# A change to a kernel

A Trainium2 kernel in raw Bass. Each change is traced through the code before it is run; then its result is given, and at the end why.

## The inputs

From the reference program:

~~~python
D_MODEL = 1024
BATCH = 1
SEQ = 256
DEPTH = 1
N_FOX_HEADS = 8
FOX_HEAD_DIM = 64
FOX_WIDTH = N_FOX_HEADS * FOX_HEAD_DIM
N_DIFF_HEADS = 4
DIFF_QK_DIM = 64
DIFF_V_DIM = 2 * DIFF_QK_DIM
DIFF_QK_WIDTH = N_DIFF_HEADS * 2 * DIFF_QK_DIM
DIFF_WIDTH = N_DIFF_HEADS * DIFF_V_DIM
MIX_WIDTH = FOX_WIDTH + DIFF_WIDTH
IN_SIZES = (FOX_WIDTH, FOX_WIDTH, FOX_WIDTH, N_FOX_HEADS,
            DIFF_QK_WIDTH, DIFF_QK_WIDTH, DIFF_WIDTH)
IN_WIDTH = sum(IN_SIZES)
IN_SPLITS = tuple(int(v) for v in np.cumsum(IN_SIZES)[:-1])
ROPE_THETA = 500000.0
ROPE_DIM = DIFF_QK_DIM // 4
D_FF = 2816
FFN_RESIDUAL_WEIGHT = 0.5
Q_BLOCK = 128
RMS_EPS = 1e-6
HG_HEADS = 8
HG_DK = 128
HG_DV = 128
HG_WIDTH = HG_HEADS * HG_DK
HG_CHUNK = 64
AT_HEADS = 8
AT_DH = 128
AT_WIDTH = AT_HEADS * AT_DH
MOBA_BLOCK = 256
MOBA_TOPK = 3
Q_CHUNK = 16
REL_BUCKETS = 32
REL_MAX_DIST = 128
D_FF_2 = -(-8 * D_MODEL // (3 * 256)) * 256
N_BRANCH = 2
NORM_EPS = 1e-6
IN_COLS = sum(IN_SIZES_2)
def setup_inputs(seed=0):
    out = dict(first_inputs(seed))
    for name, value in second_inputs(seed + 1).items():
        if name != "x":
            out[name + "_2"] = value
    return out
def setup_inputs(seed=0):
    import zlib
    import numpy as np
    out = dict(_drawn_inputs(seed))
    spreads = {}
    factors = {'ffn1_post_g': 3.858,
     'mix_post_g': 3.547,
     'fox_forget_b': 8.0,
     'diff_lambda_q1': 8.0,
     'diff_subln_g': 4.626,
     'ffn2_pre_g': 5.476,
     'ffn2_post_g': 7.928,
     'attn_norm_g_2': 5.625,
     'hg_out_norm_g_2': 8.0,
     'q_norm_g_2': 8.0,
     'k_norm_g_2': 8.0,
     'rel_bias_table_2': 5.003,
     'ffn_norm_g_2': 5.363}
    for name, (base, spread) in spreads.items():
        noise = np.random.default_rng([zlib.crc32(name.encode()), seed]).standard_normal(out[name].shape)
        drawn = base * np.exp(spread * noise) if base else spread * noise
        out[name] = __import__('jax').numpy.asarray(drawn.astype(out[name].dtype))
    for name, factor in factors.items():
        out[name] = (out[name] * factor).astype(out[name].dtype)
    return out
~~~

## The kernel

This version passes the check below. Parts that the changes do not touch are left out, as marked.

~~~python
from contextlib import ExitStack
import numpy as np
import concourse.bass as bass
from concourse import mybir
F32 = mybir.dt.float32
F32R = mybir.dt.float32r
BF16 = mybir.dt.bfloat16
U8 = mybir.dt.uint8
ALU = mybir.AluOpType
ACT = mybir.ActivationFunctionType
AX = mybir.AxisListType.X
P = 128
S = 256
TT = S // P
D = 1024
KT = D // P
# ... lines 17 to 19 left out
BLK = 512
RING = 3
PIECE = 2048
# ... lines 23 to 33 left out
FQ, FK, FV, DQ, DK, DV, MIX = (512 * n for n in range(7))
# ... lines 35 to 39 left out
N_WIN = N_FFN1 + FFN_PIECES
N_WOUT = N_WIN + 12
N_FFN2 = N_WOUT + 4
N_WIN2 = N_FFN2 + FFN_PIECES
# ... lines 44 to 49 left out
TURN_AFTER = {T_WOUT: N_WOUT, T_WOUT2: N_WAT}
# ... lines 51 to 53 left out
C_ID, C_TRI, C_ONES, C_MASK, C_COS, C_SIN, C_SAME = 0, 128, 256, 384, 512, 528, 544
C_END = 608
HG_FIRST, HG_LEAD, MOBA_FIRST = 24, 3, 56
HG_STEPS = (8, 6, 6)
HG_PIECES = 8
MOBA_Q_SQUARES = [44, 48]
WIN_GROUPS = [1, 0]
# ... lines 61 to 67 stand in the diff
HALF = 64
QX, QY, QZ, QN = 0, 48, 80, 96
HG_BANK_USES = TT * (1 + N_RADIX)
R_LAM, R_FB, R_END = 0, 256, 264
G_TURN, G_QG, G_KG, G_GAM, G_END = 0, 72, 73, 74, 90
def constants():
    c = np.zeros((P, C_END), np.float32)
# ... lines 75 to 97 left out
def per(ap, m):
    n = ap.shape[1]
    return ap.rearrange("p (k o) -> p k o", o=1).to_broadcast([ap.shape[0], n, m])
def build(nc, x_d, wg_d, wu_d, wd_d, win_d, wout_d, win2_d, whg_d, wat_d, wout2_d,
          fixed_d, rows_d, post_d, bias_parts_d, level_d, out_d, row_d, skew_d):
    with ExitStack() as ctx:
# ... lines 104 to 112 left out
        raw = sb("raw", [P, RING, PIECE])
        whi = sb("whi", [P, RING, PIECE], F32R)
        wlo = sb("wlo", [P, RING, PIECE], F32R)
# ... lines 116 to 123 left out
        proj = sb("proj", [P, TT, PROJ])
# ... lines 125 to 153 left out
        den = sb("den", [P, 4])
        rden = sb("rden", [P, 12])
# ... lines 156 to 173 left out
        def heads(ap, n):
            return ap.rearrange("p (h n) -> p h n", h=n)
# ... lines 176 to 180 left out
        raw_in = [sem(f"raw_in{s}") for s in range(RING)]
        hi_ready, lo_ready, piece_used = sem("hi_ready"), sem("lo_ready"), sem("piece_used")
# ... lines 183 to 206 left out
        rden_ready, ratio_ready, mixed = sem("rden_ready"), sem("ratio_ready"), sem("mixed")
# ... lines 208 to 210 left out
        pT_full, pT_a, pT_d, pv_done, o_out = sem("pT_full"), sem("pT_a"), sem("pT_d"), sem("pv_done"), sem("o_out")
# ... lines 212 to 221 left out
        for f in (N_FFN1, N_FFN2, N_FFN3):
            EXTRA[f + FFN_PIECES - 1] = 0
        for n in (N_WIN, N_FFN2, N_WIN2, N_FFN3):
            EXTRA[n], EXTRA[n + 1] = 1, 2
        extra_hi = [proj_rounded[:, 0, TOEP:TOEP + PIECE], proj_rounded[:, 0, 4096:4096 + PIECE],
                    proj_rounded[:, 1, 4096:4096 + PIECE]]
        extra_lo = [proj_rounded[:, 1, TOEP:TOEP + PIECE], proj_rounded[:, 0, 4096 + PIECE:4096 + 2 * PIECE],
                    proj_rounded[:, 1, 4096 + PIECE:4096 + 2 * PIECE]]
        def split_weights(k):
# ... lines 231 to 236 stand in the diff
                former -= RING
            return former
        block = ctx.enter_context(nc.Block())
        def landed(k, r):
            return 32 * (k // RING + (1 if k % RING == 2 else 0)) + 32 * r
        turned = acc[:, 1, :, :]
        def pair(p):
# ... lines 244 to 253 left out
            return score_banks(p)[:, h, S:S + P] if p < 8 else early(p)[:, h * P:(h + 1) * P]
        def late_both(p):
            return score_banks(p)[:, :, 0:S] if p < 8 else heads(late(p), 2)
        def early_both(p):
            return score_banks(p)[:, :, S:S + P] if p < 8 else heads(early(p), 2)
        def o_place(p, h, t):
            return gu[:, 1 - t, 0:P]
        def fox_place(p):
# ... lines 262 to 268 stand in the diff
            return (acc[:, 0, :, :], tp)[b]
        def total(m, t, b):
            return wout_banks(b)[:, t, :] if m == 1 else acc[:, t, b, :]
        def laid(p, h0):
            q = 4 * h0 + 4 + sum(MOBA_BEHIND) * (p % 4)
            out = []
            for n in MOBA_BEHIND if p % 4 < 3 else MOBA_LAST:
# ... lines 276 to 288 left out
        def win_place(b, t):
            if b < 3:
                return proj[:, t, DQ + b * BLK:DQ + (b + 1) * BLK]
# ... lines 292 to 294 left out
        fox_q, fox_k = (heads(proj[:, t, FOX_TURNED:FOX_TURNED + 4 * S], 4) for t in range(TT))
# ... lines 296 to 298 left out
        decay_parts = heads(decay_words.bitcast(BF16), 3)
        aug_words = [heads(proj[:, t, FOX_AUG:FOX_AUG + 4 * P], 4) for t in range(TT)]
        aug_q, aug_k = (heads(proj[:, t, FOX_AUG:FOX_AUG + 4 * P].bitcast(BF16), 4) for t in range(TT))
# ... lines 302 to 317 left out
        def turned_place(u, t, h):
            if u in (T_WHG, T_WOUT2):
                return [heads(proj_rounded[:, t, col + h * BLK:col + (h + 1) * BLK], 4) for col in (HF, HG)]
# ... lines 321 to 337 left out
        for name in ("pre0", "post0", "pre1", "diff", "post1", "pre2", "post2", "pre3", "moba_q", "moba_k", "hg",
# ... lines 339 to 341 left out
            elif name in ("moba_q", "moba_k"):
# ... lines 343 to 359 left out
        ACC_AFTER = [N_WIN, N_FFN2, N_WIN2, N_FFN3, N_END]
# ... lines 361 to 379 left out
            return attnT[:, 1, 4 * t:4 * t + 4, :].rearrange("p h n -> p (h n)")
        def product_n(r, t):
            return TT * (r + 1) + t + 1
        def decayed(t):
            return proj[:, t, AV:AV + D]
        def in_blocks(ap, m):
            return ap.rearrange("p (h b n) -> p h b n", h=16, n=4 * m)
# ... lines 387 to 398 stand in the diff
            def gate_or_up(w, k, r, c):
                dst = raw[:, k % RING, :].rearrange("p (k n) -> p k n", k=KT)
                load(k, r, [(dst[:, 4 * a:4 * a + 4, :],
                             w.rearrange("(k p) n -> p k n", p=P)[:, 4 * a:4 * a + 4, bass.ds(c * FC, FC)])
                            for a in range(2)])
            def down(f, k, r, c):
                dst = raw[:, k % RING, :].rearrange("p (k n) -> p k n", k=2)
                load(k, r, [(dst[:, w, :], wd_d[f][bass.ds(c * FC + w * P, P), :]) for w in range(2)])
            def x_part(t, h):
                sp.dma_start(x[:, t, h * BLK:(h + 1) * BLK], x_d[t * P:(t + 1) * P, h * BLK:(h + 1) * BLK])\
                  .then_inc(x_in[2 * t + h], 16)
            def half_piece(j, a):
                dst = raw[:, j, :].rearrange("p (k n) -> p k n", k=4)
                for w, m in enumerate((wg_d[0], wu_d[0])):
                    sp.dma_start(dst[:, 2 * a:2 * a + 2, w * FC:(w + 1) * FC],
# ... lines 414 to 424 left out
            def ffn(f, n0):
# ... lines 426 to 431 left out
                if f == 0:
                    sp.dma_start(fixed[:, G_END + P:], fixed_d[:, G_END + P:]).then_inc(fixed_in, 16)
                gate_or_up(wu_d[f], n0 + 3, 0, 1)
                down(f, n0 + 4, 0, 0)
                with sp.Fori(2, NC - 1) as c:
# ... lines 437 to 444 left out
            def wide(w, k, r, col, j):
                dst = raw[:, k % RING, :].rearrange("p (k n) -> p k n", k=4)
                src = w.rearrange("(k p) n -> p k n", p=P)
                load(k, r, [(dst[:, 2 * a:2 * a + 2, :], src[:, 4 * j + 2 * a:4 * j + 2 * a + 2, bass.ds(col, BLK)])
# ... lines 449 to 456 left out
            def post_gain(m):
                if m:
                    sp.wait_ge(x_half, 2 * TT * m)
                else:
                    sp.wait_ge(dve_setup, 1)
                sp.dma_start(post[:, :], post_d[m:m + 1, :].to_broadcast([P, D])).then_inc(post_in, 16)
# ... lines 463 to 469 left out
            two_blocks(wout_d, N_WOUT, [(0, 1), (1, 1), (0, 0), (1, 0)])
            ffn(1, N_FFN2)
# ... lines 472 to 477 left out
            with sp.Fori(2, 6) as i:
# ... lines 479 to 483 left out
            for t in range(TT):
                for b in range(2):
                    for c in range(2 if t and b else 1):
                        sp.wait_ge(x_half, bank_n(4, t, b) + c)
                        at = slice(b * BLK + c * S, b * BLK + (c + 1) * S) if t and b else slice(b * BLK, (b + 1) * BLK)
                        sp.dma_start(out_d[t * P:(t + 1) * P, at], x[:, t, at]).then_inc(out_in, 16)
            sp.wait_ge(out_in, 16 * (2 * TT + 1))
        @block.tensor
        def _(pe):
            def three(out, hi, lo, w_hi, w_lo, start, stop, after_first=None):
                pe.matmul(out, hi, w_hi, start=start, stop=False)
                if after_first is not None:
                    after_first()
                pe.matmul(out, hi, w_lo, start=False, stop=False)
                return pe.matmul(out, lo, w_hi, start=False, stop=stop)
            def half(k, r, banks, j, t, u=None, tiles=range(4), first_j=0, after_first=None):
                if t == 0 and tiles[0] == 0:
                    pe.wait_ge(lo_ready, k + 1 + 3 * r)
                w_hi, w_lo = (w.rearrange("p (k n) -> p k n", k=4) for w in split_weights(k))
                for a in tiles:
                    hi, lo = stationary(u, t, j, a)
                    mm = three(banks[:, t, :], hi, lo,
                               w_hi[:, a, :], w_lo[:, a, :], start=j == first_j and a == 0, stop=j != first_j and a == 3,
# ... lines 507 to 527 left out
            def turn_by_rows(banks, a, src):
                for n in range(2):
                    at = slice(64 * n, 64 * n + 64)
# ... lines 531 to 553 left out
            def first_block():
# ... lines 555 to 568 left out
                def product(j, t, a, rests=None):
                    w_hi, w_lo = (w.rearrange("p (k n) -> p k n", k=4)[:, a, :] for w in split_weights(j))
                    hi, lo = (place[:, a, :] for place in turned_place(u, t, j))
                    pe.matmul(gu[:, t, :], hi, w_hi, start=j == 0 and a == 0, stop=False)
                    pe.matmul(gu[:, t, :], lo, w_hi, start=False, stop=False)
                    if rests is not None:
                        pe.wait_ge(*rests)
                    return pe.matmul(gu[:, t, :], hi, w_lo, start=False, stop=j == 1 and a == 3)
# ... lines 577 to 597 left out
                pe.wait_ge(hi_ready, 1)
                product(0, 0, 3, rests=(lo_ready, 1))
# ... lines 600 to 607 left out
                pe.wait_ge(hi_ready, 2)
                product(1, 0, 2, rests=(lo_ready, 2))
# ... lines 610 to 634 left out
            def ffn(f, n0, u_next):
# ... lines 636 to 652 left out
                def features(k, r, banks):
                    pe.wait_ge(lo_ready if k != n0 + 2 else hi_ready, k + 1 + 3 * r)
                    w_hi, w_lo = (w.rearrange("p (k n) -> p k n", k=KT) for w in split_weights(k))
# ... lines 656 to 659 left out
                    if k == n0 + 2:
                        pe.wait_ge(lo_ready, k + 1)
# ... lines 662 to 666 left out
                def down(k, r, hT, first, t, ends=False):
                    if t == 0:
                        pe.wait_ge(lo_ready, k + 1 + 3 * r)
                    w_hi, w_lo = (w.rearrange("p (k n) -> p k n", k=2) for w in split_weights(k))
# ... lines 671 to 677 left out
                def last_down(k, t):
                    if t == 0:
                        pe.wait_ge(lo_ready, k + 1)
                    w_hi, w_lo = (w.rearrange("p (k n) -> p k n", k=2) for w in split_weights(k))
# ... lines 682 to 783 left out
            def turn_weights(p):
# ... lines 785 to 791 left out
                if pair(p)[0] == 0:
# ... lines 793 to 797 left out
                    pe.wait_ge(rden_ready, p + 1)
# ... lines 799 to 810 left out
            def values(p):
# ... lines 812 to 814 left out
                if kind == 0:
# ... lines 816 to 827 left out
                    mm.then_inc(pv_done, 1)
# ... lines 829 to 841 left out
                mm.then_inc(pv_done, 1)
# ... lines 843 to 845 left out
            def diff_and_fox():
# ... lines 847 to 881 left out
                for p in range(4, 8):
# ... lines 883 to 896 left out
                    products(FOX_BEHIND[p][1])
# ... lines 898 to 908 left out
            def two_heads(n):
# ... lines 910 to 913 left out
                elif n == 7:
                    pe.wait_ge(rstd_row, 3)
                elif n:
                    pe.wait_ge(head_sum, 2 * n - 4)
                pe.wait_ge(lo_ready, k + 1)
                w_hi, w_lo = (w.rearrange("p (k n) -> p k n", k=KT) for w in split_weights(k))
                for a in range(2):
                    for i in range(KT):
                        both = act_in[:, i, :, :].rearrange("p a n -> p (a n)")
                        pe.matmul(banks[:, a, :], w_hi[:, i, a * P:(a + 1) * P], both, start=i == 0, stop=False)
                for a in range(2):
                    for i in range(KT):
                        mm = pe.matmul(banks[:, a, 0:S], w_lo[:, i, a * P:(a + 1) * P], act_in[:, i, 0, :],
                                       start=False, stop=i == KT - 1)
                    mm.then_inc(piece_used if a else head_full, 1)
            def hg_diagonal(t):
# ... lines 930 to 933 left out
                for h in range(8):
                    for a in range(2):
                        at = slice(a * HALF, (a + 1) * HALF)
# ... lines 937 to 939 left out
            def hg_four(r, t):
# ... lines 941 to 943 left out
                for h in range(8):
                    for a in range(2):
                        at = slice(a * HALF, (a + 1) * HALF)
# ... lines 947 to 1018 left out
            half(N_WOUT + 1, 0, wout_banks(1), 1, 0, tiles=[2, 3], first_j=1)
            half(N_WOUT + 1, 0, wout_banks(1), 1, 1, first_j=1)
            pe.wait_ge(fox_lo_ready, 3)
            half(N_WOUT + 2, 0, wout_banks(0), 0, 0, tiles=[0, 1, 2], first_j=1)
            pe.wait_ge(fox_lo_ready, 4)
            half(N_WOUT + 2, 0, wout_banks(0), 0, 0, tiles=[3], first_j=1).then_inc(acc_bank, 1)
            half(N_WOUT + 3, 0, wout_banks(1), 0, 0, first_j=1).then_inc(acc_bank, 1)
            half(N_WOUT + 2, 0, wout_banks(0), 0, 1, first_j=1)
            half(N_WOUT + 3, 0, wout_banks(1), 0, 1, tiles=[0], first_j=1)
            turn_x_half(T_FFN2, 0)
            half(N_WOUT + 3, 0, wout_banks(1), 0, 1, tiles=[1], first_j=1)
            turn_x_half(T_FFN2, 1)
            half(N_WOUT + 3, 0, wout_banks(1), 0, 1, tiles=[2, 3], first_j=1)
            start_block(T_FFN2, N_FFN2, gu)
            ffn(1, N_FFN2, T_WIN2)
# ... lines 1034 to 1109 left out
            start_block(T_FFN3, N_FFN3, gu)
            ffn(2, N_FFN3, None)
        @block.scalar
        def _(act):
            def hi(k, r=0):
                act.wait_ge(raw_in[k % RING], landed(k, r))
                if isinstance(r, int) and k >= RING and k not in EXTRA:
# ... lines 1117 to 1123 stand in the diff
                for i in which:
                    f = turn_n(u) + i
                    act.wait_ge(turn_scaled, scaled_n(f))
                    act.activation(turned_place(u, *FILLS[u][i])[0], heads(tmp[:, f % 2, :], 4), ACT.Copy)\
                       .then_inc(act_hi_ready, 1)
            def x_sums(m, t):
                if m:
# ... lines 1131 to 1143 left out
            def norms_between(m, u, n1):
# ... lines 1145 to 1147 left out
                if u in (T_WIN, T_WIN2):
                    hi(n1 + 2)
# ... lines 1150 to 1155 left out
                if u in (T_FFN2, T_FFN3):
                    hi(n1 + 2)
# ... lines 1158 to 1162 left out
            def ffn(f, n0, n1):
# ... lines 1164 to 1176 left out
                def hidden(c, a):
                    act.wait_ge(h_ready, h0 + 2 * c + 1 + a)
                    act.activation(hT_hi[:, a, :], hid[:, a, :], ACT.Copy).then_inc(hT_hi_ready, 1)
# ... lines 1180 to 1190 left out
                act.activation(row, turned_rstd, ACT.Copy).then_inc(rstd_row, 1)
                act.wait_ge(hT_full, 3 * f + 1)
                act.activation(hT_hi[:, :, :], turned_hid, ACT.Copy).then_inc(hT_hi_ready, 1)
# ... lines 1194 to 1212 left out
                if n1 is not None:
                    hi(n1)
                edge_silu(last - 2, NC - 1, 1)
                for t in range(TT):
                    if t and n1 is not None:
                        hi(n1 + 1)
                    act.wait_ge(hT_full, 3 * f + 2 + t)
                    act.activation(last_hT(act_hi, t), heads(gu[:, t, 0:S], 2), ACT.Copy).then_inc(hT_hi_ready, 1)
            def evac(g, used, dst):
                act.wait_ge(piece_used, used)
                src = block_banks(g)[:, 0, :]
                act.activation(dst, heads(src, 8) if len(dst.shape) == 3 else src, ACT.Copy, scale=rstd[:, 0:1])\
# ... lines 1225 to 1230 left out
            def next_hi(n0, g0, h):
                if h % 2:
                    hi(n0 + h // 2 + RING)
            def after(n0, g0, h):
                block_out(n0, g0, h)
                next_hi(n0, g0, h)
            def q_out(p):
                kind, i = pair(p)
                act.wait_ge(qkT_full, p + 1)
                if kind == 1:
                    act.activation(q_sb[:, 0, :], turned[:, 0, 0:S], ACT.Copy, scale=FOX_SCALE).then_inc(qT_ready, 1)
                elif kind == 0:
                    act.activation(fox_q[:, i, :], turned[:, 0, 0:S], ACT.Copy, scale=FOX_SCALE).then_inc(qT_ready, 1)
                else:
                    act.activation(q_sb[:, :, :], heads(turned[:, 0, :], 2), ACT.Copy,
                                   scale=cols[:, G_QG:G_QG + 1]).then_inc(qT_ready, 1)
            def exps(p):
                act.wait_ge(nmax_ready, p + 1)
                if p:
                    act.wait_ge(pT_full, p)
                    act.wait_ge(rden_ready, p)
                src = logits(p)
                if pair(p)[0]:
                    n = 4 * (p % 2)
                    for r, part in enumerate((late_half, early_half)):
                        cols = slice(S, 3 * P) if r else slice(0, S)
                        for h in range(2):
                            at = 2 * r + h
                            ins = act.activation(e_sb[:, h, cols], part(p, h) if p < 8 else src[:, h, cols], ACT.Exp,
                                                 bias=nmx[:, n + at:n + at + 1], accum_out=den[:, at:at + 1])
# ... lines 1261 to 1263 left out
                for h in range(2):
                    act.activation(e_sb[:, h, 0:S], late_half(p, h), ACT.Exp, bias=nmx[:, n + h:n + h + 1],
                                   accum_out=den[:, h:h + 1])
                    last = act.activation(e_sb[:, h, S:3 * P], early_half(p, h), ACT.Exp,
                                          bias=nmx[:, n + 2 + h:n + 3 + h], accum_out=den[:, 2 + h:3 + h])
                last.then_inc(exp_done, 1)
            def fox_hi(p):
                act.wait_ge(o_out, p + 1)
                act.activation(heads(act_hi[:, p - 4, :], 2), fox_scaled(p), ACT.Copy).then_inc(fox_hi_ready, 1)
            def weights_out(p):
                act.wait_ge(pT_full, p + 1)
                if p:
                    act.wait_ge(pv_done, p)
                n = (4 * P, S, 3 * P)[pair(p)[0]]
                to = pT_sb if pair(p)[0] else fox_pT
                act.activation(to[:, 0, 0:n], turned[:, 0, 0:n], ACT.Copy).then_inc(pT_a, 1)
            def diff_and_fox():
                def first_out(p):
                    n = 6 * (p % 2)
                    act.wait_ge(pv_done, p + 1)
                    act.wait_ge(rden_ready, p + 1)
                    act.activation(proj[:, 0, MIX + BLK + p * P:MIX + BLK + (p + 1) * P], o_place(p, 0, 0), ACT.Copy,
                                   scale=rden[:, n + 2:n + 3]).then_inc(o_first, 1)
                def squares(i):
                    act.wait_ge(o_out, i + 1)
                    act.wait_ge(o_first, i + 1)
                    for t in range(TT):
                        src = proj[:, t, MIX + BLK + i * P:MIX + BLK + (i + 1) * P]
# ... lines 1292 to 1295 left out
                next_hi(N_WIN, 0, 11)
# ... lines 1297 to 1301 left out
                next_hi(N_WIN, 0, 13)
# ... lines 1303 to 1307 left out
                next_hi(N_WIN, 0, 15)
# ... lines 1309 to 1314 left out
                next_hi(N_WIN, 0, 17)
# ... lines 1316 to 1321 left out
                next_hi(N_WIN, 0, 19)
                squares(3)
                q_out(5)
                exps(4)
                next_hi(N_WIN, 0, 21)
                fills(T_WOUT, 0)
                block_out(N_WIN, 0, 23)
# ... lines 1329 to 1342 stand in the diff
                act.activation(attn_hi(p - 8), heads(gu[:, 0, :], 2), ACT.Copy).then_inc(attn_hi_ready, 1)
            def attention_between(p0, n0, g0, h0):
                block_out(n0, g0, h0 - 1)
                q_out(p0)
                next_hi(n0, g0, h0 - 1)
                for p in range(p0, p0 + 4):
                    here = [halves(q) for q in laid(p, h0)]
# ... lines 1350 to 1352 left out
                    if p < p0 + 3:
                        next_hi(n0, g0, first)
                    block_out(n0, g0, last)
                    weights_out(p)
                    if p == p0 + 3:
                        next_hi(n0, g0, first)
                    next_hi(n0, g0, last)
                    for h in here[1]:
                        block_out(n0, g0, h)
                        if p < p0 + 3:
                            next_hi(n0, g0, h)
# ... lines 1364 to 1371 left out
            def first_hi(j, a, n):
                cut = slice(a * BLK, (a + n) * BLK)
                act.wait_ge(part_in[2 * j + a // 2], 32)
                act.activation(split_weights(j)[0][:, cut], raw[:, j, cut], ACT.Copy)\
                   .then_inc(hi_ready if a + n == 4 else part_hi, 1)
            def first_turned(i, *tiles):
                for a in tiles:
# ... lines 1379 to 1382 left out
                    ins = act.activation(first_place(i, a)[0], first_bank(i, a), ACT.Copy, scale=first_gain(i, a))
                    ins.then_inc(act_hi_ready if a == 3 else tile_hi, 1)
            def row_from_bank():
                act.wait_ge(row_product, 1)
                act.activation(proj[0:8, 0, 0:S], gu[0:8, 1, 0:S], ACT.Copy).then_inc(row_copied, 1)
            def first_setup():
# ... lines 1389 to 1392 left out
                act.activation(fgw_split[:, :, 0, :], fgw[:, :, :], ACT.Copy).then_inc(act_setup, 1)
# ... lines 1394 to 1434 left out
            hi(N_FFN2)
            hi(N_FFN2 + 1)
            norms_between(1, T_FFN2, N_FFN2)
            ffn(1, N_FFN2, N_WIN2)
# ... lines 1439 to 1445 left out
            act.activation(head_row, tp[:, 0, 0:S], ACT.Copy).then_inc(rstd_row, 1)
            for n in range(HG_PIECES):
                hi(N_WIN2 + 7 + n)
                if n < 4:
                    for i in (2 * n, 2 * n + 1):
                        z = heads(head_sums_at[:, i % 2, :], 2)
# ... lines 1452 to 1465 left out
            def spread(r, t):
# ... lines 1467 to 1471 left out
                for i, at in ((1, QY), (0, QX), (2, QZ)):
                    n = (3 - i) * m
                    place = hg_queries(t)[:, :, at:at + n * HALF // (4 * m)].rearrange("p h (b n) -> p h b n", n=n)
                    ins = act.activation(place[:, :, :, 0:m], q[:, :, :, (i + 1) * m:(i + 2) * m], ACT.Copy)
# ... lines 1476 to 1491 left out
            def unpack(t):
                act.wait_ge(hg_copied, product_n(N_RADIX - 1, t))
                for a in range(2):
                    at = slice(a * HALF, (a + 1) * HALF)
                    ins = act.activation(attnT[at, 2 * t, :, at], heads(packed(t)[at, :], 8), ACT.Copy)
# ... lines 1497 to 1499 left out
            for t in range(TT):
                act.activation(attnT[0:HALF, 2 * t, :, HALF:P], heads(acc[t * HALF:(t + 1) * HALF, 0, 0, :], 8), ACT.Copy)\
# ... lines 1502 to 1511 left out
            act.activation(attnT[:, 1, :, :], heads(acc[:, 0, :, :].rearrange("p b n -> p (b n)"), 8), ACT.Copy)\
# ... lines 1513 to 1530 left out
            for h in left:
                next_hi(N_WIN2, 6, h)
# ... lines 1533 to 1554 left out
        def _(pool):
            steps = [0]
            def link(ins):
                steps[0] += 1
                ins.then_inc(pool_step, 1)
                pool.wait_ge(pool_step, steps[0])
            def norm(name, tile=None):
                for m, t, col, n, inv in norms:
# ... lines 1563 to 1573 left out
                    link(pool.tensor_scalar(ms[:, 0:n], sums[:, col:col + n], inv, EPS, ALU.mult, ALU.add))
# ... lines 1575 to 1589 left out
            link(pool.memset(mhalf[:, :], -0.5))
# ... lines 1591 to 1597 left out
            link(pool.memset(aug_q, -1.0))
            link(pool.memset(aug_k, 1.0))
# ... lines 1600 to 1603 left out
            for t in range(TT):
                qk = proj[:, t, DQ:DQ + D].rearrange("p (g n) -> p g n", g=16)
# ... lines 1606 to 1612 left out
                link(pool.tensor_tensor(part[3], x1, s, ALU.mult))
                pool.tensor_tensor(x1, part[0], part[1], ALU.subtract)
                link(pool.tensor_tensor(x2, part[2], part[3], ALU.add))
# ... lines 1616 to 1619 left out
            for n in range(2):
                link(pool.tensor_copy(decay_parts[:, n, :], whole))
                link(pool.tensor_tensor(decay_rest[n], whole, decay_parts[:, n, :], ALU.subtract))
                whole = decay_rest[n]
            link(pool.tensor_copy(decay_parts[:, 2, :], whole))
# ... lines 1625 to 1641 left out
            for t in range(TT):
                for r in range(N_RADIX):
# ... lines 1644 to 1646 left out
                    link(pool.tensor_tensor(end[:, :, 1:2], f[:, :, 2:3], f[:, :, 3:4], ALU.mult))
                    link(pool.tensor_tensor(end[:, :, 0:1], f[:, :, 1:2], end[:, :, 1:2], ALU.mult))
                    ins = pool.tensor_tensor(whole, f[:, :, 0:1], end[:, :, 0:1], ALU.mult)
                    if r < N_RADIX - 1:
                        link(ins)
# ... lines 1652 to 1659 left out
            for t in range(TT):
                v = heads(proj[:, t, AK:AK + D], 8)
                ins = pool.tensor_tensor(v, v, per(rstd[:, 42 + 8 * t:50 + 8 * t], P), ALU.mult)
# ... lines 1663 to 1665 left out
            for t in range(TT):
                pool.dma_start(heads(proj[:, t, HI:HI + D], 8),
# ... lines 1668 to 1672 left out
        @block.vector
        def _(dve):
            steps = [0]
            def link(ins):
                steps[0] += 1
                ins.then_inc(dve_step, 1)
                dve.wait_ge(dve_step, steps[0])
# ... lines 1680 to 1692 stand in the diff
                dve.wait_ge(turn_full, f + 1)
                if f >= 2:
                    dve.wait_ge(act_lo_ready, f - 1)
                at = G_TURN + 8 * u + 4 * FILLS[u][i][1]
                dve.tensor_tensor(heads(tmp[:, f % 2, :], 4), heads(fill_bank(u, i), 4),
                                  per(cols[:, at:at + 4], P), ALU.mult).then_inc(turn_scaled, 1)
            def fill_rest(u, i):
                f = turn_n(u) + i
                dve.wait_ge(act_hi_ready, f + 1)
                hi, rest = turned_place(u, *FILLS[u][i])
                dve.tensor_tensor(rest, heads(tmp[:, f % 2, :], 4), hi.bitcast(F32), ALU.subtract)\
                   .then_inc(act_lo_ready, 1)
            def fills(u, *which):
                for first in which[::2]:
                    for i in (first, first + 1):
                        fill_scaled(u, i)
                    for i in (first, first + 1):
                        fill_rest(u, i)
            def fill_by_halves(u, *which):
                for i in which:
                    fill_scaled(u, i)
                    fill_rest(u, i)
# ... lines 1715 to 1734 left out
                                             op0=ALU.mult, op1=ALU.add).then_inc(x_half, 1)
            def residual(j, t, b):
                await_bank(dve, j, t, b)
                dve.tensor_tensor(columns(x, t, b), columns(x, t, b), acc[:, t, b, :], ALU.add).then_inc(x_half, 1)
            def norms_between(m, u, n1):
                if m == 3:
                    residual(m, 0, 0)
# ... lines 1742 to 1753 stand in the diff
                    residual(m, 1, 1)
                else:
                    gained(m, 1, 0)
                    fill_scaled(u, 1)
                    mean(m, 1)
                    gained(m, 1, 1)
                    fill_rest(u, 1)
                    postnorm(m, 1)
                fill_by_halves(u, 2, 3)
                lo(n1 + 2)
            def ffn(f, n0, n1):
# ... lines 1765 to 1788 left out
                def hidden(c, a):
                    dve.wait_ge(hT_hi_ready, t0 + 2 * c + a)
                    dve.tensor_tensor(hT_lo[:, a, :], hid[:, a, :], hT_hi[:, a, :].bitcast(F32), ALU.subtract).then_inc(hT_lo_ready, 1)
                product(0, 0)
                product(0, 1)
                lo(n0 + 3)
                lo(n0 + 4)
# ... lines 1796 to 1798 left out
                dve.tensor_tensor(hT_lo[:, :, :], turned_hid, hT_hi[:, :, :].bitcast(F32), ALU.subtract)                   .then_inc(hT_lo_ready, 1)
                if f == 0:
                    first_setup()
                lo(n0 + 5)
                for a in range(2):
                    up_parts(n0 + 3, 0, 1, a)
                lo(n0 + 6)
                for a in range(2):
                    hidden(1, a)
                lo(n0 + 7)
                with dve.Fori(2, NC - 1) as c:
                    for a in range(2):
                        gate_parts(n0 + 5, c - 2, c, a)
                    lo(n0 + 8, c - 2)
                    lo(n0 + 9, c - 2)
# ... lines 1814 to 1817 left out
                    lo(n0 + 10, c - 2)
                lo(n0 + 3 * NC - 1)
                product(NC - 1, 0)
                if n1 is not None:
                    lo(n1)
                product(NC - 1, 1)
                for t in range(TT):
                    dve.wait_ge(hT_hi_ready, t0 + 2 * NC - 2 + t)
                    dve.tensor_tensor(last_hT(act_lo, t), heads(gu[:, t, 0:S], 2), last_hT(act_hi, t).bitcast(F32),
                                      ALU.subtract).then_inc(hT_lo_ready, 1)
            def evac(g, used, dst):
                dve.wait_ge(piece_used, used)
                src = block_banks(g)[:, 1, :]
                dve.tensor_scalar(dst, heads(src, 8) if len(dst.shape) == 3 else src, rstd[:, 1:2], None, ALU.mult)\
# ... lines 1832 to 1837 left out
            def next_lo(n0, g0, h):
                j = h // 2
                if h % 2:
                    lo(n0 + j + RING)
# ... lines 1842 to 1844 left out
            def k_out(p):
# ... lines 1846 to 1849 left out
                elif kind == 0:
                    dve.tensor_copy(fox_k[:, i, :], turned[:, 1, 0:S]).then_inc(kT_ready, 1)
                else:
                    dve.tensor_scalar(k_sb[:, :, :], heads(turned[:, 1, :], 2), cols[:, G_KG:G_KG + 1], None, ALU.mult)\
                       .then_inc(kT_ready, 1)
            def maxima(p):
                dve.wait_ge(scores_done, p + 1)
                lt, el = late_both(p), early_both(p)
                if p >= 8:
                    if p >= 10:
                        dve.wait_ge(exp_done, p - 1)
                    i, dst = p - 8, logits(p)
                    b = [heads(proj[:, t, HI + i * S:HI + (i + 1) * S], 2) for t in range(TT)]
                    for t in range(TT):
                        dve.scalar_tensor_tensor(out=dst[:, :, t * P:(t + 1) * P], in0=lt[:, :, t * P:(t + 1) * P],
                                                 scalar=MOBA_SCALE, in1=b[t], op0=ALU.mult, op1=ALU.add)
                    dve.scalar_tensor_tensor(out=dst[:, :, S:3 * P], in0=el, scalar=MOBA_SCALE, in1=b[1],
                                             op0=ALU.mult, op1=ALU.add).then_inc(logits_ready, 1)
                    dve.wait_ge(logits_ready, i + 1)
                    lt, el = dst[:, :, 0:S], dst[:, :, S:3 * P]
# ... lines 1870 to 1876 left out
            def weights_out(p):
                dve.wait_ge(pT_full, p + 1)
                if p:
                    dve.wait_ge(pv_done, p)
# ... lines 1881 to 1885 left out
            def late_reciprocals(p):
                n = 6 * (p % 2)
                dve.wait_ge(late_exp, mixed_n(p) + 1)
                dve.reciprocal(rden[:, n:n + 2], den[:, 0:2]).then_inc(late_rden, 1)
                dve.wait_ge(late_rden, mixed_n(p) + 1)
            def normed_weights(p):
                n = 6 * (p % 2)
                late_reciprocals(p)
                for h in range(2):
                    e = e_sb[:, h, 0:S]
                    ins = dve.tensor_scalar(e, e, rden[:, n + h:n + h + 1], None, ALU.mult)
                ins.then_inc(mixed, 1)
                dve.wait_ge(exp_done, p + 1)
                dve.reciprocal(rden[:, n + 2:n + 4], den[:, 2:4]).then_inc(rden_ready, 1)
                dve.wait_ge(rden_ready, p + 1)
                for h in range(2):
                    e = e_sb[:, h, S:3 * P]
                    ins = dve.tensor_scalar(e, e, rden[:, n + 2 + h:n + 3 + h], None, ALU.mult)
                ins.then_inc(mixed, 1)
            def mix(p):
                n = 6 * (p % 2)
                late_reciprocals(p)
                mix_rows(n + 4, den[:, 0:1], rden[:, n + 1:n + 2], slice(0, S), 2 * p + 1)
                dve.wait_ge(exp_done, p + 1)
                dve.reciprocal(rden[:, n + 2:n + 4], den[:, 2:4]).then_inc(rden_ready, 1)
                dve.wait_ge(rden_ready, p + 1)
                mix_rows(n + 5, den[:, 2:3], rden[:, n + 3:n + 4], slice(S, 3 * P), 2 * p + 2)
            def mix_rows(at, den1, rden2, cols, count):
                ratio = rden[:, at:at + 1]
                dve.scalar_tensor_tensor(out=ratio, in0=den1, scalar=lam[:, 5:6], in1=rden2, op0=ALU.mult, op1=ALU.mult)                   .then_inc(ratio_ready, 1)
                dve.wait_ge(ratio_ready, count)
# ... lines 1917 to 1924 stand in the diff
                                  ALU.subtract).then_inc(fox_lo_ready, 1)
            def output(p):
                kind, i = pair(p)
                if kind == 2:
                    dve.wait_ge(attn_hi_ready, i + 1)
                    dve.tensor_tensor(attn_lo(i), heads(gu[:, 0, :], 2), attn_hi(i).bitcast(F32), ALU.subtract)\
                       .then_inc(o_out, 1)
                    return
                if kind == 0:
                    dve.wait_ge(pv_done, p + 1)
                    dve.wait_ge(pT_a, p + 1)
                    dve.tensor_tensor(fox_scaled(p), fox_place(p), fox_pT[:, :, 3 * P:4 * P], ALU.mult).then_inc(o_out, 1)
                    return
                dve.wait_ge(pv_done, p + 1)
                n = 6 * (p % 2)
                dve.wait_ge(rden_ready, p + 1)
                dve.tensor_scalar(proj[:, 1, MIX + BLK + i * P:MIX + BLK + (i + 1) * P], o_place(p, 0, 1), rden[:, n:n + 1],
                                  None, ALU.mult).then_inc(o_out, 1)
            def diff_and_fox():
                def normed(i):
                    dve.wait_ge(rstd_ready, norm_n("diff", i))
                    for t in range(TT):
                        d = proj[:, t, MIX + BLK + i * P:MIX + BLK + (i + 1) * P]
# ... lines 1948 to 1957 left out
                output(0)
                maxima(1)
                half_lo(N_WIN + 9, 0)
                mix(1)
                weights_out(1)
                half_lo(N_WIN + 9, 1)
                k_out(2)
                output(1)
                block_out(N_WIN, 0, 15)
                maxima(2)
                half_lo(N_WIN + 10, 0)
                mix(2)
                weights_out(2)
                half_lo(N_WIN + 10, 1)
                k_out(3)
                output(2)
# ... lines 1974 to 1976 left out
                half_lo(N_WIN + 11, 0)
                mix(3)
                weights_out(3)
                half_lo(N_WIN + 11, 1)
                k_out(4)
                output(3)
# ... lines 1983 to 1987 left out
                half_lo(N_WOUT, 0)
                fill_scaled(T_WOUT, 0)
                fill_scaled(T_WOUT, 1)
                fox_reciprocals(4)
                half_lo(N_WOUT, 1)
                block_out(N_WIN, 0, 23)
                fill_rest(T_WOUT, 0)
                weights_out(4)
                maxima(5)
                k_out(6)
                output(4)
                fill_rest(T_WOUT, 1)
                fox_reciprocals(5)
                half_lo(N_WOUT + 1, 0)
                weights_out(5)
                maxima(6)
# ... lines 2004 to 2021 stand in the diff
                k_out(p0)
                also(p0 - 1)
                put_off = [h0 - 1]
                for p in range(p0, p0 + 4):
                    here = [[h for h in halves(q) if h % 2] for q in laid(p, h0)]
                    maxima(p)
                    pieces = [n0 + h // 2 + RING for h in put_off]
                    for k in pieces:
                        half_lo(k, 0)
# ... lines 2031 to 2034 left out
                    for k in pieces:
                        half_lo(k, 1)
# ... lines 2037 to 2043 left out
                    output(p)
# ... lines 2045 to 2051 left out
            def first_lo(j, a, n):
                cut = slice(a * BLK, (a + n) * BLK)
                if a + n == 4:
                    dve.wait_ge(hi_ready, j + 1)
                else:
                    dve.wait_ge(part_hi, a + 1 if j == 0 else 4)
                w_hi, w_lo = split_weights(j)
                dve.tensor_tensor(w_lo[:, cut], raw[:, j, cut], w_hi[:, cut].bitcast(F32), ALU.subtract)\
                   .then_inc(lo_ready if a + n == 4 else part_lo, 1)
            def first_rest(i, *tiles):
                for a in tiles:
# ... lines 2063 to 2067 left out
                    ins = dve.scalar_tensor_tensor(out=rest, in0=first_bank(i, a), scalar=first_gain(i, a),
                                                   in1=hi.bitcast(F32), op0=ALU.mult, op1=ALU.subtract)
                    ins.then_inc(act_lo_ready if a == 3 else tile_lo, 1)
            def first_setup():
# ... lines 2072 to 2077 left out
                dve.tensor_tensor(fgw_split[:, :, 1, :], fgw[:, :, :], fgw_split[:, :, 0, :].bitcast(F32), ALU.subtract)\
                   .then_inc(dve_setup, 1)
                g = cols[:, G_TURN + 8 * T_WOUT + 4:G_TURN + 8 * T_WOUT + 8]
                link(dve.tensor_scalar(g, g, 1.0 - LAM_INIT, None, ALU.mult))
# ... lines 2082 to 2093 left out
            fill_scaled(T_FFN1, 2)
            first_lo(1, 0, 2)
            fill_rest(T_FFN1, 2)
            fill_scaled(T_FFN1, 3)
            first_lo(1, 2, 2)
            fill_rest(T_FFN1, 3)
            lo(2)
# ... lines 2101 to 2109 left out
            link(dve.tensor_tensor(lb[:, 0, :], g0, g1, ALU.max))
            dve.tensor_tensor(lb[:, 1, :], g0, lb[:, 0, :], ALU.subtract)
            dve.tensor_tensor(lb[:, 2, :], g1, lb[:, 0, :], ALU.subtract).then_inc(lb_in, 1)
# ... lines 2113 to 2118 left out
            for t in range(TT):
                ins = dve.scalar_tensor_tensor(out=lf[:, 2, t, :], in0=tp[:, 0, P * t + 8:P * t + 16],
                                               scalar=rstd[:, t:t + 1], in1=rows[:, R_FB:R_FB + 8], op0=ALU.mult, op1=ALU.add)
            link(ins)
            for t in range(TT):
                ins = dve.scalar_tensor_tensor(out=lf[:, 1, t, :], in0=tp[:, 0, P * t:P * t + 8],
                                               scalar=rstd[:, t:t + 1], in1=lf[:, 2, t, :], op0=ALU.mult, op1=ALU.add)
            link(ins)
# ... lines 2127 to 2129 left out
            link(dve.tensor_tensor(lb[:, 5, :], lb[:, 3, :], lb[:, 4, :], ALU.add))
            link(dve.reciprocal(lb[:, 0, :], lb[:, 5, :]))
            link(dve.tensor_tensor(lb[:, 6, :], lb[:, 3, :], lb[:, 0, :], ALU.mult))
            dve.tensor_scalar(lb[:, 7, :], lb[:, 6, :], -1.0, 1.0, ALU.mult, ALU.add)
            dve.wait_ge(lam_exp, 1)
            link(dve.tensor_tensor(lam[:, 4:5], lam[:, 2:3], lam[:, 3:4], ALU.subtract))
            dve.tensor_scalar(lam[:, 5:6], lam[:, 4:5], -1.0, -LAM_INIT, ALU.mult, ALU.add)
            dve.wait_ge(gate_log, 2)
            dve.scalar_tensor_tensor(out=lf[:, 0, :, :], in0=lf[:, 1, :, :], scalar=0.0, in1=lf[:, 4, :, :],
                                     op0=ALU.min, op1=ALU.subtract).then_inc(log_f_ready, 1)
# ... lines 2140 to 2145 left out
            lo(N_WOUT + 3)
            lo(N_FFN2)
            norms_between(1, T_FFN2, N_FFN2)
            ffn(1, N_FFN2, N_WIN2)
            norms_between(2, T_WIN2, N_WIN2)
            dve.wait_ge(rstd_ready, norm_n("pre3", 1))
            for b in range(2):
                lo(N_WIN2 + 3 + 2 * b)
                evac(6 + b, N_WIN2 + 2 + 2 * b, proj[:, 1, HI + b * BLK:HI + (b + 1) * BLK])
                lo(N_WIN2 + 4 + 2 * b)
            def summed(i):
# ... lines 2157 to 2163 left out
                elif i >= 10:
# ... lines 2165 to 2174 left out
            def query(i):
                dve.wait_ge(head_sum, 9 + i)
                dve.scalar_tensor_tensor(out=head_places(proj, HQ, i), in0=heads(head_sums_at[:, i % 2, :], 2), scalar=HG_SCALE,
                                         in1=heads(head_row, 2), op0=ALU.mult, op1=ALU.mult).then_inc(hg_q0, 1)
            for n in range(HG_PIECES):
# ... lines 2180 to 2188 left out
                if n < HG_PIECES - 1:
                    lo(N_WIN2 + 7 + n)
# ... lines 2191 to 2237 left out
            def keep_diagonal(t):
                dve.wait_ge(hg_prod, t + 1)
                dve.tensor_tensor(heads(packed(t), 8), heads(tp[:, t, :], 8),
# ... lines 2241 to 2256 left out
            def square_sums(name, t):
                dve.wait_ge(head_squares, head_n(name, t) - head_n("diff", 3))
                at = {"moba_q": 26, "moba_k": 42, "hg": 10}[name] + 8 * t
                dve.tensor_reduce(sums[:, at:at + 8], heads(xs[:, t, :], 8), AX, ALU.add).then_inc(head_sums, 1)
# ... lines 2261 to 2296 left out
            for t in range(TT):
                dve.wait_ge(rstd_ready, norm_n("moba_q", t))
                v = heads(proj[:, t, AQ:AQ + D], 8)
                ins = dve.tensor_tensor(v, v, per(rstd[:, 26 + 8 * t:34 + 8 * t], P), ALU.mult)
# ... lines 2301 to 2304 left out
            for t in range(TT):
                dve.wait_ge(rstd_ready, norm_n("hg", t))
                dve.tensor_tensor(heads(proj[:, t, HQ:HQ + D], 8), heads(acc[:, t, :, :].rearrange("p b n -> p (b n)"), 8),
                                  per(rstd[:, 10 + 8 * t:18 + 8 * t], P), ALU.mult).then_inc(hg_out, 1)
# ... lines 2309 to 2415 left out
~~~

## The check

Each version is built for the chip and then run in the instruction-level simulator with its race detector on. The run must end, and the outputs must be finite and agree with the reference within bounds. A version can fail by a data race, a semaphore race, a deadlock, NaN or inf, wrong values, a read of memory that it has not written, or a refusal by the build. The simulator fills memory that was never written with NaN and refuses most reads of bytes that still belong to an earlier tile.

## Change 1, to the kernel above

~~~diff
--- before.py
+++ after.py
@@ -61,7 +61,7 @@
 DIFF_FROM, DIFF_LEAD, DIFF_BEHIND = 12, (4, 2), (6, 1, 2)
 FOX_LEAD = (3, 3)
 MOBA_BEHIND, MOBA_LAST = (9, 2, 3), (9, 2, 0)
-FOX_BEHIND = {4: (2, 1), 5: (2, 1), 6: (1, 1), 7: (0, 0)}
+FOX_BEHIND = {4: (2, 1), 5: (2, 1), 6: (2, 0), 7: (0, 0)}
 BY_B, BY_J = [(0, 0), (0, 1), (1, 0), (1, 1)], [(0, 0), (1, 0), (0, 1), (1, 1)]
 RADIX = [1, 4, 16]
 N_RADIX = len(RADIX)
@@ -231,6 +231,10 @@
             if k in EXTRA:
                 return extra_hi[EXTRA[k]], extra_lo[EXTRA[k]]
             return whi[:, k % RING, :], wlo[:, k % RING, :]
+        def raw_place(k):
+            if k in (N_FFN2, N_FFN2 + 1):
+                return proj[:, k - N_FFN2, DQ:DQ + PIECE]
+            return raw[:, k % RING, :]
         def slot_former(k):
             former = k - RING
             while former in EXTRA:
@@ -262,7 +266,7 @@
             return score_banks(p)[:, :, 3 * P:4 * P]
         fox_pT = proj[:, :, FOX_WEIGHTS:FOX_WEIGHTS + BLK]
         def fox_rden(p):
-            return proj[:, p % 2, MIX:MIX + S]
+            return proj[:, p % 2, MIX + BLK:MIX + BLK + S]
         def fox_scaled(p):
             return heads(dec_sb[:, p % 2, 0:S], 2)
         def wout_banks(b):
@@ -387,12 +391,15 @@
         @block.sync
         def _(sp):
             def load(k, r, parts):
-                if k >= RING:
+                if k in (N_FFN2, N_FFN2 + 1):
+                    sp.wait_ge(pv_done, 4)
+                    sp.wait_ge(hi_ready, k - RING + 1)
+                elif k >= RING:
                     sp.wait_ge(lo_ready, k - RING + 1 + 3 * r)
                 for dst, src in parts:
                     sp.dma_start(dst, src).then_inc(raw_in[k % RING], 16)
             def gate_up(f, k, r, c, j):
-                dst = raw[:, k % RING, :].rearrange("p (k n) -> p k n", k=4)
+                dst = raw_place(k).rearrange("p (k n) -> p k n", k=4)
                 load(k, r, [(dst[:, :, w * FC:(w + 1) * FC],
                              m.rearrange("(k p) n -> p k n", p=P)[:, 4 * j:4 * j + 4, bass.ds(c * FC, FC)])
                             for w, m in enumerate((wg_d[f], wu_d[f]))])
@@ -1117,7 +1124,7 @@
                     act.wait_ge(piece_used, slot_former(k) + 1 + 3 * r)
                 elif k >= RING and k not in EXTRA:
                     act.wait_ge(piece_used, k - RING + 1 + 3 * r)
-                act.activation(split_weights(k)[0], raw[:, k % RING, :], ACT.Copy).then_inc(hi_ready, 1)
+                act.activation(split_weights(k)[0], raw_place(k), ACT.Copy).then_inc(hi_ready, 1)
             def fills(u, *which):
                 if u in TURN_AFTER:
                     act.wait_ge(piece_used, TURN_AFTER[u])
@@ -1329,14 +1336,14 @@
                 fills(T_WOUT, 1)
                 for p in range(4, 8):
                     weights_out(p)
+                    if p == 4:
+                        next_hi(N_WIN, 0, 23)
                     if p < 6:
                         q_out(p + 2)
                     if p < 7:
                         exps(p + 1)
                     else:
                         hi(N_WOUT + 3)
-                    if p == 4:
-                        next_hi(N_WIN, 0, 23)
                     fox_hi(p)
             def rounded_out(p):
                 act.wait_ge(pv_done, p + 1)
@@ -1680,13 +1687,20 @@
             def lo(k, r=0):
                 dve.wait_ge(hi_ready, k + 1 + 3 * r)
                 w_hi, w_lo = split_weights(k)
-                dve.tensor_tensor(w_lo, raw[:, k % RING, :], w_hi.bitcast(F32), ALU.subtract).then_inc(lo_ready, 1)
+                dve.tensor_tensor(w_lo, raw_place(k), w_hi.bitcast(F32), ALU.subtract).then_inc(lo_ready, 1)
             def half_lo(k, b):
                 dve.wait_ge(hi_ready, k + 1)
                 w_hi, w_lo = (w[:, b * PIECE // 2:(b + 1) * PIECE // 2] for w in split_weights(k))
                 ins = dve.tensor_tensor(w_lo, raw[:, k % RING, b * PIECE // 2:(b + 1) * PIECE // 2], w_hi.bitcast(F32),
                                         ALU.subtract)
                 if b:
+                    ins.then_inc(lo_ready, 1)
+            def tiles_lo(k, a, n):
+                dve.wait_ge(hi_ready, k + 1)
+                cut = slice(a * BLK, (a + n) * BLK)
+                w_hi, w_lo = (w[:, cut] for w in split_weights(k))
+                ins = dve.tensor_tensor(w_lo, raw_place(k)[:, cut], w_hi.bitcast(F32), ALU.subtract)
+                if a + n == 4:
                     ins.then_inc(lo_ready, 1)
             def fill_scaled(u, i):
                 f = turn_n(u) + i
@@ -1742,12 +1756,20 @@
                     residual(m, 0, 1)
                     lo(n1 + 1)
                 else:
-                    lo(n1 + 1)
+                    if m == 1:
+                        tiles_lo(n1 + 1, 0, 2)
+                    else:
+                        lo(n1 + 1)
                     gained(m, 0, 0)
                     mean(m, 0)
                     gained(m, 0, 1)
                     postnorm(m, 0)
-                fill_by_halves(u, 0)
+                fill_scaled(u, 0)
+                if m == 1:
+                    tiles_lo(n1 + 1, 2, 1)
+                fill_rest(u, 0)
+                if m == 1:
+                    tiles_lo(n1 + 1, 3, 1)
                 if m == 3:
                     residual(m, 1, 0)
                     fill_by_halves(u, 1)
@@ -1917,8 +1939,10 @@
                 dve.scalar_tensor_tensor(out=e_sb[:, 0, cols], in0=e_sb[:, 1, cols], scalar=ratio, in1=e_sb[:, 0, cols],
                                          op0=ALU.mult, op1=ALU.add).then_inc(mixed, 1)
             def fox_reciprocals(p):
+                n = 6 * (p % 2)
                 dve.wait_ge(exp_done, p + 1)
-                dve.reciprocal(heads(fox_rden(p), 4), per(den[:, :], 64)).then_inc(rden_ready, 1)
+                link(dve.reciprocal(rden[:, n:n + 4], den[:, :]))
+                dve.tensor_copy(heads(fox_rden(p), 4), per(rden[:, n:n + 4], 64)).then_inc(rden_ready, 1)
             def fox_lo(p):
                 dve.wait_ge(fox_hi_ready, p - 3)
                 dve.tensor_tensor(heads(act_lo[:, p - 4, :], 2), fox_scaled(p), heads(act_hi[:, p - 4, :].bitcast(F32), 2),
@@ -2004,18 +2028,18 @@
                 k_out(7)
                 output(5)
                 fox_lo(4)
+                half_lo(N_WOUT + 1, 1)
                 fox_reciprocals(6)
-                half_lo(N_WOUT + 1, 1)
                 maxima(7)
                 weights_out(6)
+                fox_lo(5)
+                half_lo(N_WOUT + 2, 0)
                 output(6)
-                fox_lo(5)
                 fox_reciprocals(7)
-                half_lo(N_WOUT + 2, 0)
                 weights_out(7)
+                half_lo(N_WOUT + 2, 1)
+                output(7)
                 fox_lo(6)
-                output(7)
-                half_lo(N_WOUT + 2, 1)
                 fox_lo(7)
             def attention_between(p0, n0, g0, h0, also=lambda p: None):
                 block_out(n0, g0, h0 - 1)
~~~

### Trace

1. The hunks, in order.
 - `FOX_BEHIND[6]` goes from (1, 1) to (2, 0), on the PE product order.
 - `raw_place` puts pieces N_FFN2 and N_FFN2+1 in `proj[:, 0 or 1, DQ:DQ + PIECE]`.
 - `fox_rden` moves from MIX to MIX+BLK.
 - `load` gets waits on `pv_done` and `hi_ready`; `gate_up`, `hi` and `lo` use `raw_place`.
 - Scalar `next_hi(N_WIN, 0, 23)` moves ahead of `q_out(6)`.
 - `tiles_lo` is new and splits `lo(n1 + 1)` for m == 1.
 - `fox_reciprocals` becomes a reciprocal into `rden`, then a broadcast copy.
 - The DVE fox tail is reordered.

2. Product count. Before: (2+1)+(2+1)+(1+1)+0 = 8. After: 3+3+2+0 = 8. Only one product moves earlier within p=6. Could it need a low part that DVE produces only after something waiting on PE's p=6 work? The last early products may touch N_WOUT+1, whose wait is `lo_ready >= N_WOUT + 2`. `half_lo(N_WOUT + 1, 1)` now follows `output(5)` and `fox_lo(4)`, ahead of `fox_reciprocals(6)`. `output(5)` needs `pv_done` 6, which comes from p=5. `fox_lo(4)` needs `fox_hi(4)`, which waits `o_out` 5. Neither waits for p=6, so no cycle appears. The exact product list is left out.

3. Addresses. DQ = 512·3 = 1536 and PIECE = 2048, so the DMAs cover columns 1536..3583 of t=0 and t=1: DQ, DK, DV and MIX..MIX+511. The diff outputs sit at MIX+BLK = 3584..4095, just outside. Old `fox_rden` at 3072..3327 would have been inside, and new `fox_rden` at 3584..3839 is outside.

4. Are DQ, DK and DV dead when the DMA starts? The gate is `sp.wait_ge(pv_done, 4)`. `values(p)` increments once per pair, so 4 means pairs 0..3, the diff pairs, are finished. MATMULs start and complete in program order per the Trainium skill's TensorE page, so the q/k turns and V reads of those pairs are complete. Evacuation writes and the pool rotation precede those PE reads. FOX_WEIGHTS, FOX_TURNED and FOX_AUG have values in omitted lines, so overlap with 1536..3583 cannot be read off. `aug_q`/`aug_k` are memset before the diff q/k work, and `fox_q` is written while diff pairs still run, which suggests other columns for those two.

5. Semaphore counts. N_FFN2 shares `raw_in[k % 3]` with N_WOUT+1. Its load waits `hi_ready >= N_FFN2 - 2 = N_WOUT + 2`, so `hi(N_WOUT + 1)` has completed, and that instruction sits behind Scalar's wait on the previous `landed` value. For N_FFN2+1 the wait is N_WOUT+3, so `hi(N_WOUT + 2)` is done. No two loads of one semaphore are in flight. Two DMAs of 16 still give 32 per piece, so `landed` is unchanged. N_FFN2+3 waits `lo_ready >= N_FFN2 + 1`, after the former piece on its semaphore, and its raw slot was last read for N_WOUT+1. Only gate/up pieces n0 and n0+1 take the new place; loop pieces N_FFN2+5 and above never match. This closes.

6. The `load` no longer implies `lo(N_WOUT + 1)`. Does `hi(N_FFN2)` now overwrite live data at `proj_rounded[:, 0, 4096:6144]`? It has no `piece_used` wait, being in EXTRA. On Scalar it follows `diff_and_fox()`, whose last step `fox_hi(7)` waits `o_out` 8. `output(7)` waited `pv_done` 8 and `pT_a` 8, so the fox PE reads of that region are over. Closed by `act.wait_ge(o_out, p + 1)`.

7. Does `fox_rden(4)` overwrite diff outputs 0 and 1 of t=0 before PE turns them? DVE runs `fill_scaled(T_WOUT, 0)` and `fill_scaled(T_WOUT, 1)` before `fox_reciprocals(4)`, and each waits `turn_full`. PE's first Wout products use j=1 for both t, which matches fills 0 and 1 being the diff half. `squares(3)` on Scalar precedes `exps(4)`, and `fox_reciprocals(4)` waits `exp_done` 5. DVE's own normed work is earlier on its queue, and `link` makes DVE wait for the later reciprocal before the copy that overwrites it. The overwrite is ordered.

8. New `rden` writes: p=4 writes columns 0..3, p=5 writes 6..9. The last Scalar readers are `first_out(2)` (column 2) and `first_out(3)` (column 8). `squares(3)` waits `o_first` 4 and comes before `exps(4)`, hence before `exp_done` 5. The copy reads what the reciprocal just wrote; the Trainium skill says on its Vector page that a DRAIN does not make that safe. Here `link` attaches `dve_step` and waits for it, and it is outside any device loop, so the counter stays exact. `den` is rewritten by `exps(p + 1)` only after `rden_ready` p+1, which the copy raises after the reciprocal. Shapes are [P,4] broadcast to [P,4,64] into 256 columns, in F32. Values are equal to before.

9. Scalar order. `next_hi(N_WIN, 0, 23)` is `hi(N_WIN + 14)` = `hi(N_WOUT + 2)`. It needs the load, gated by `lo_ready >= N_WOUT`, and `piece_used >= N_WOUT`. `block_out(N_WIN, 0, 23)` already ran on Scalar, so N_WIN+11 has been used; its low part was made during p=3. Putting it before `q_out(6)` blocks on nothing later.

10. DVE tail.
 - `fox_lo(5)` waits `fox_hi_ready` 2. Scalar's p=5 trip runs `weights_out(5)`, `q_out(7)`, `exps(6)` and `fox_hi(5)`, needing `nmax_ready` 7, `rden_ready` 6 and `o_out` 6, all issued by DVE earlier.
 - `output(6)` needs `pT_a` 7, the first step of Scalar's p=6 trip. `exps(7)` needs `maxima(7)` and `rden_ready` 7, both earlier.
 - `fox_reciprocals(7)` then gets `exp_done` 8.
 - `output(7)` precedes `fox_lo(6)`. It writes `dec_sb[:, 1]`, while `fox_lo(6)` reads `dec_sb[:, 0]`. The old `dec_sb[:, 1]` readers are `fox_hi(5)` and `fox_lo(5)`, both before it.
 - Scalar's p=7 `hi(N_WOUT + 3)` needs `lo_ready` N_WOUT+1 and N_WOUT used, independent of `output(7)`.

 No cycle.

11. `tiles_lo(n1 + 1)`: tiles 0..1, then 2, then 3. Only a+n = 4 increments, once, before `lo(n1 + 2)`. The cuts 0:1024, 1024:1536 and 1536:2048 cover the piece. `hi(N_FFN2 + 1)` precedes Scalar's `norms_between`. `fill_rest(u, 0)` waits a Scalar fill that depends on `turn_scaled`, just issued. The turns of x do not take this weight piece. For other m the sequence equals `fill_by_halves(u, 0)`.

12. The riskiest new access is the early DMA of N_FFN2 and N_FFN2+1 into `proj` columns 1536..3583, closed by `sp.wait_ge(pv_done, 4)` together with the move of `fox_rden` to 3584. What stays open is the unseen position of FOX_WEIGHTS and the unseen product list. No printed line shows a fault, so the forecast is a pass.

Verdict before the run: it passes the check (chance of passing: 77 in 100).

### Result

The version passed the check. It also gave the right result on a Trainium2 chip.

## Why change 1 passed

A near version failed with a semaphore race:

~~~text
SemaphoreRace: SP (I-186) increments semaphore 119:raw_in1 from 480 to 496 and is not ordered after Activation (I-4521)'s wait for it >= 480, which can be met by SP (I-177) (incremented it to 464), SP (I-178) (incremented it to 480) and also by SP (I-178) (incremented it to 480) and this update: on hardware the wait may pass after either.
~~~

From that version to this one:

~~~diff
--- before.py
+++ after.py
@@ -394,4 +394,5 @@
                 if k in (N_FFN2, N_FFN2 + 1):
                     sp.wait_ge(pv_done, 4)
+                    sp.wait_ge(hi_ready, k - RING + 1)
                 elif k >= RING:
                     sp.wait_ge(lo_ready, k - RING + 1 + 3 * r)
~~~

The change stages two pieces in `proj` through `raw_place`, so their loads no longer need a free `raw` slot. They still use `raw_in[k % RING]`, and N_FFN2 = N_WOUT + 4 shares one semaphore with N_WOUT + 1.

The near version had only `sp.wait_ge(pv_done, 4)`, which says nothing about who has passed the wait on `raw_in`. In the message, I-177 and I-178 bring raw_in1 to 464 and 480, and I-186 takes it to 496 without being ordered after Activation's wait for >= 480. Likely that wait is `hi(N_WOUT + 1)` and I-186 a load of N_FFN2: if FC is 256 and N_FFN1 is 0, N_WOUT + 1 is 46 and `landed` gives 32 * 15 = 480.

`sp.wait_ge(hi_ready, k - RING + 1)` closes it. For N_FFN2 it asks for N_WOUT + 2, which `hi(N_WOUT + 1)` raises only after passing its own wait.

The rule behind the message: an increment that a wait did not count, but that could help meet it, must be ordered after that wait or after the increments that the wait counted. The Trainium skill's DMA page gives the chip's reason: with two DMAs in flight on one semaphore, early engine completions of the later can fill the earlier count. The old `lo_ready` wait gave this order too, since `half_lo` waits on `hi_ready`. The near version on a chip: not run.

The trace in hindsight. The forecast was right. Step 5 decided it: it derived `hi_ready >= N_WOUT + 2` and saw that the earlier wait on the shared `raw_in` had been passed. Step 12 named the `proj` write as riskiest and credited `pv_done` and the moved `fox_rden`; the near version shows that the semaphore also needed its own line. Step 4 left the place of FOX_WEIGHTS, FOX_TURNED and FOX_AUG open and took one `pv_done` increment per pair from partly printed code. Step 7 inferred the fill order from unseen `FILLS`, and step 2 left the product list open. The pass shows no conflict in the simulator over these, and the chip run gave the right result.

To carry over. When a load's destination moves and its old wait is replaced, check that the new waits still order its DMA increments after the consumer's wait for the previous load on the same semaphore, or after the increments which that wait counts, as well as protecting the new bytes.
